# A change to a kernel

A Trainium2 kernel in raw Bass. Each change is traced through the code before it is run; then its result is given, and at the end why.

## The inputs

From the reference program:

~~~python
D_MODEL = 2048
BATCH = 1
SEQ = 512
DEPTH = 1
DEC_BATCH = 8
DEC_SEQ = 4
PAST_LEN = 4096
PAGE_SIZE = 128
D_MIX = D_MODEL
D_POOL = D_MIX // 2
POOL_WINDOWS = (2, 4, 8, 16)
POOL_GROUP = D_POOL // len(POOL_WINDOWS)
MAX_WIN = max(POOL_WINDOWS)
POOL_STATE = MAX_WIN - 1
D_SGU = D_MIX - D_POOL
SGU_HEADS = 8
SGU_HEAD_DIM = D_SGU // SGU_HEADS
CHUNK = 128
D_IN = D_POOL + 2 * D_SGU
MEM_LEN = 256
MEM_HEADS = 4
MEM_HEAD_DIM = D_MODEL // MEM_HEADS
PEER_HEADS = 8
PEER_N_KEYS = 128
PEER_N_EXPERTS = PEER_N_KEYS * PEER_N_KEYS
PEER_QUERY_DIM = 256
PEER_HALF = PEER_QUERY_DIM // 2
PEER_TOPK = 16
PEER_BLOCK = 128
ALPHA = (2.0 * DEPTH) ** 0.25
BETA = (8.0 * DEPTH) ** -0.25
LN_EPS = 1e-5
kernel_name = "hybrid_pool_sgu_peer_mem_decode_step"
_drawn_inputs = setup_inputs
def setup_inputs(seed: int = 0) -> dict:
    key = jax.random.key(seed)
    ks = jax.random.split(key, 32)
    def nrm(k, shape, scale=1.0):
        return jax.random.normal(k, shape, dtype=jnp.float32) * scale
    L, D = DEPTH, D_MODEL
    return {
        'x_prompt': nrm(ks[0], (BATCH, SEQ, D)),
        'x_sample': nrm(ks[1], (DEC_BATCH, DEC_SEQ, D)),
        'mem_prompt': nrm(ks[2], (BATCH, MEM_LEN, D)),
        'cache_pool': nrm(ks[3], (L, DEC_BATCH, POOL_STATE, D_POOL)),
        'cache_mem_k': nrm(ks[4], (L, DEC_BATCH, MEM_LEN, MEM_HEADS, MEM_HEAD_DIM)),
        'cache_mem_v': nrm(ks[5], (L, DEC_BATCH, MEM_LEN, MEM_HEADS, MEM_HEAD_DIM), BETA),
        'w_in': nrm(ks[6], (L, D, D_IN), D ** -0.5),
        'pool_w': nrm(ks[7], (L, len(POOL_WINDOWS), POOL_GROUP, POOL_GROUP), POOL_GROUP ** -0.5),
        'pool_scale': 1.0 + nrm(ks[8], (L, D_POOL), 0.02),
        'sgu_ln_g': 1.0 + nrm(ks[9], (L, D_SGU), 0.02),
        'sgu_ln_b': nrm(ks[10], (L, D_SGU), 0.02),
        'sgu_w': nrm(ks[11], (L, SGU_HEADS, CHUNK, CHUNK), CHUNK ** -0.5),
        'sgu_b': 1.0 + nrm(ks[12], (L, SGU_HEADS, CHUNK), 0.02),
        'w_out': nrm(ks[13], (L, D_MIX, D), BETA * D_MIX ** -0.5),
        'ln1_g': 1.0 + nrm(ks[14], (L, D), 0.02),
        'ln1_b': nrm(ks[15], (L, D), 0.02),
        'w_mq': nrm(ks[16], (L, D, D), D ** -0.5),
        'w_mk': nrm(ks[17], (L, D, D), D ** -0.5),
        'w_mv': nrm(ks[18], (L, D, D), BETA * D ** -0.5),
        'w_mo': nrm(ks[19], (L, D, D), BETA * D ** -0.5),
        'ln2_g': 1.0 + nrm(ks[20], (L, D), 0.02),
        'ln2_b': nrm(ks[21], (L, D), 0.02),
        'peer_wq': nrm(ks[22], (L, D, PEER_HEADS * PEER_QUERY_DIM), D ** -0.5),
        'peer_subkeys': nrm(ks[23], (L, 2, PEER_N_KEYS, PEER_HALF), PEER_HALF ** -0.5),
        'peer_u': nrm(ks[24], (L, PEER_N_EXPERTS, D), D ** -0.5),
        'peer_v': nrm(ks[25], (L, PEER_N_EXPERTS, D), BETA),
        'ln3_g': 1.0 + nrm(ks[26], (L, D), 0.02),
        'ln3_b': nrm(ks[27], (L, D), 0.02),
    }
def setup_inputs(seed=0):
    import zlib
    import numpy as np
    out = dict(_drawn_inputs(seed))
    spreads = {}
    factors = {'sgu_ln_g': 7.86,
     'sgu_ln_b': 8.426,
     'sgu_b': 2.792,
     'ln3_g': 24.166,
     'ln3_b': 23.602,
     'pool_scale': 3.002}
    for name, (base, spread) in spreads.items():
        noise = np.random.default_rng([zlib.crc32(name.encode()), seed]).standard_normal(out[name].shape)
        drawn = base * np.exp(spread * noise) if base else spread * noise
        out[name] = __import__('jax').numpy.asarray(drawn.astype(out[name].dtype))
    for name, factor in factors.items():
        out[name] = (out[name] * factor).astype(out[name].dtype)
    return out
~~~

## The kernel

This version passes the check below. Parts that the changes do not touch are left out, as marked.

~~~python
from contextlib import ExitStack
import concourse.bass as bass
from concourse import mybir
ALU = mybir.AluOpType
ACT = mybir.ActivationFunctionType
AX = mybir.AxisListType
F32 = mybir.dt.float32
FR = mybir.dt.float32r
U32 = mybir.dt.uint32
P = 128
D = 2048
KC = D // P
SEQ = 512
NT = SEQ // P
DB, DS = 8, 4
NS = DB * DS
T = SEQ + NS
HT = T // 2
D_POOL = 1024
PC = D_POOL // P
WINDOWS = (2, 4, 8, 16)
STATE = 15
SH = 8
# ... lines 24 to 29 left out
S = P
# ... lines 31 to 45 left out
MK0, MV0, V0, U0, A0, WO0, MQ0, MO0, WQ0, NPANEL = 0, 16, 32, 40, 48, 56, 72, 88, 104, 120
BASE = 16512
XB = KC * T * 4
H_HI, H_LO, Y_HI, Y_LO = (BASE + n * XB for n in range(4))
RAW = BASE + 4 * XB
W_HI = RAW + 2 * D * 4
W_LO = W_HI + 2 * D * 4
CST = W_LO + 2 * D * 4
TMP = CST + 2368
TOP = 229344
def program(nc, a, o):
    ctx = ExitStack()
    with ctx:
        def at(name, offset, shape, dt=F32):
            size = 4
            for s in shape[1:]:
                size *= s
            assert offset + size <= TOP, name
            return nc.alloc_sbuf_tensor_at(name, shape, dt, offset=offset)
        def sem(name):
            return ctx.enter_context(nc.semaphore(name))
        h_hi = at("h_hi", H_HI, [P, KC, T], FR)
        h_lo = at("h_lo", H_LO, [P, KC, T], FR)
        r = at("r", H_HI, [P, KC, T])
        y_hi = at("y_hi", Y_HI, [P, KC, T], FR)
        y_lo = at("y_lo", Y_LO, [P, KC, T], FR)
        raw = at("raw", RAW, [P, 2, KC, P])
        w_hi = at("w_hi", W_HI, [P, 2, KC, P], FR)
        w_lo = at("w_lo", W_LO, [P, 2, KC, P], FR)
        ident = at("ident", CST, [P, P])
# ... lines 76 to 81 left out
        pscale = at("pscale", CST + 1984, [P, PC])
        inv_n = at("inv_n", CST + 2016, [P, 4, 16])
# ... lines 84 to 89 left out
        pp = [ctx.enter_context(nc.psum_tensor(f"pp{i}", [P, 2, 512], F32)) for i in range(2)]
        pt2 = ctx.enter_context(nc.psum_tensor("pt", [P, 2, 512], F32))
        pt = [pt2[:, i, :] for i in range(2)]
        pl = ctx.enter_context(nc.psum_tensor("pl", [P, 2, 512], F32))
# ... lines 94 to 106 left out
        lo_ready = sem("lo_ready")
        panel_done = sem("panel_done")
        evacuated = sem("evacuated")
# ... lines 110 to 140 left out
        sgu_norm, norm1, norm2 = Norm(0, 0, 8), Norm(1, 8, 16, 3), Norm(2, 24, 16, 3)
        block = ctx.enter_context(nc.Block())
        def pe_panel(pe, u, x_hi, x_lo, first=False, n=T):
            s = u[1]
            pe.wait_ge(lo_ready, u[0] + 1)
            if not first:
                pe.wait_ge(evacuated, u[0] - 1)
            parts = [(0, 0, HT), (1, HT, T)] if n == T else [(0, 0, n)]
            for k in range(KC):
                for w, x in ((w_hi, x_hi), (w_hi, x_lo), (w_lo, x_hi)):
                    for b, t0, t1 in parts:
                        last = nc.tensor.matmul(pp[s][:, b, 0:t1 - t0], w[:, s, k, :], x[:, k, t0:t1],
                                                start=(k == 0 and w is w_hi and x is x_hi),
                                                stop=(k == KC - 1 and w is w_lo))
            last.then_inc(panel_done, 1)
        def act_split(act, u, first=False):
            s = u[1]
            act.wait_ge(raw_in[s], u[2])
            if not first:
                act.wait_ge(panel_done, u[0] - 1)
            nc.scalar.activation(w_hi[:, s], raw[:, s], ACT.Copy).then_inc(hi_ready, 1)
        def dve_split(dve, u):
            s = u[1]
            dve.wait_ge(hi_ready, u[0] + 1)
            nc.vector.tensor_tensor(w_lo[:, s], raw[:, s], w_hi[:, s].bitcast(F32),
                                    ALU.subtract).then_inc(lo_ready, 1)
        def num(u):
            return (u, u % 2, 16 * (u // 2 + 1))
# ... lines 169 to 171 left out
        def pairs(eng, u0, n, body, skip_first=0, skip_last=0, issued=0):
# ... lines 173 to 181 left out
        def act_norm(act, nm, gain, bias, buf, hi_out=None, after=None):
            nm.wait(act, "mu", 1)
            nc.scalar.activation(mu[:, :, :], pl[:, :, 0:HT], ACT.Copy).then_inc(nsem["mu_out"], 1)
# ... lines 185 to 191 left out
        def act_apply(act, nm, gain, bias, hi_out=None, after=None):
            nm.wait(act, "veps", 1)
            nc.scalar.activation(rs[:, :, :], rs[:, :, :], ACT.Sqrt).then_inc(nsem["std"], 1)
            for c in range(nm.n + 1):
                if c < nm.n:
# ... lines 197 to 199 left out
                    nc.scalar.activation(ya[:, c % nm.slots, :], yt[:, c % 2, :], ACT.Identity,
                                         scale=gain[:, c:c + 1], bias=bias[:, c:c + 1]).then_inc(nsem["ya"], 1)
                if hi_out is not None and c >= 1:
                    nm.wait(act, "ya", c)
                    nc.scalar.activation(hi_out[:, c - 1, :], ya[:, (c - 1) % nm.slots, :], ACT.Copy).then_inc(nsem["hi"], 1)
# ... lines 205 to 208 left out
        def dve_norm(dve, nm, buf, lo_out=None, hi=None, after=None):
            nm.wait(dve, "mu_out", 1)
            for c in range(nm.n):
                nc.vector.tensor_tensor(buf[:, c, :], buf[:, c, :], flat(mu[:, :, :]), ALU.subtract).then_inc(nsem["xc"], 1)
            nm.wait(dve, "var", nm.n)
            nc.vector.tensor_scalar(rs[:, :, :], pl[:, :, 0:HT], EPS, None, ALU.add).then_inc(nsem["veps"], 1)
            dve_apply(dve, nm, buf, lo_out, hi, after)
        def dve_apply(dve, nm, buf, lo_out=None, hi=None, after=None, less=None):
# ... lines 217 to 219 left out
            for c in range(nm.n + 2):
# ... lines 221 to 227 left out
                if lo_out is not None and c >= 2:
                    k = c - 2
                    nm.wait(dve, "hi", k + 1)
                    nc.vector.tensor_tensor(lo_out[:, k, :], ya[:, k % nm.slots, :], hi[:, k, :].bitcast(F32),
                                            ALU.subtract).then_inc(nsem["used"], 1)
                if after is not None:
                    after(c)
        def act_shift(act, k):
            act.wait_ge(shift_done, k)
            nc.scalar.activation(mu[:, :, :], pl[:, :, 0:HT], ACT.Copy, scale=float(KC)).then_inc(shift_out, 1)
        def act_square(act, nm, c, slot, buf=r, squares=sq):
# ... lines 239 to 243 left out
        def act_summed(act, u0, nm, split):
            def body(u, c):
                split(u)
                if isinstance(u[0], int) and c == 1:
                    act_shift(act, nm.k)
                elif isinstance(u[0], int) and c == 2:
                    act_square(act, nm, 0, 0)
                    act_square(act, nm, 1, 1)
                elif not isinstance(u[0], int) or c >= 3:
                    act_square(act, nm, c - 1, 1 - u[1])
            pairs(act, u0, KC, body, skip_first=4)
            act_square(act, nm, KC - 1, 1)
            act_split(act, num(u0 + KC + 1))
            act_mean(act, nm)
        def act_mean(act, nm):
            nm.wait(act, "mu", 1)
            nc.scalar.activation(mu[:, :, :], pl[:, :, 0:HT], ACT.Copy).then_inc(nsem["mu_out"], 1)
        def dve_less_shift(nm, c, buf=r):
            nc.vector.tensor_tensor(buf[:, c, :], buf[:, c, :], flat(mu[:, :, :]), ALU.subtract).then_inc(nsem["xc"], 1)
# ... lines 263 to 270 left out
        def pool_less_mean(pool, nm, buf=r):
            nm.wait(pool, "mu_out", 1)
            for c in range(KC):
                nc.gpsimd.tensor_tensor(buf[:, c, :], buf[:, c, :], flat(mu[:, :, :]), ALU.subtract).then_inc(less_mu, 1)
# ... lines 275 to 281 left out
        NG = KC // 4
        def row_views(m, part):
            _, rn, hi, lo, t0 = row_tiles[m // NG]
# ... lines 285 to 289 left out
        kv_bank = [pt[0][:, :], pt[1][:, :]] + [pp[x][:, y, :] for x in range(2) for y in range(2)] + \
                  [pl[:, y, :] for y in range(2)]
        vt = at("vt", Y_HI, [P, SH, T])
        st = at("st", Y_HI + SH * T * 4, [P, SH, T])
        sgu_bias = at("sgu_bias", Y_LO, [P, SH, P])
        ws_t = at("ws_t", Y_LO + 8192, [P, SH, P])
        ws_s = at("ws_s", Y_LO + 12288, [NS, SH, NS])
        vns = at("vns", Y_LO + 13312, [NS, SH, P])
        vn = at("vn", TMP + 8 * 2176, [P, 2, NT, P])
        ug = at("ug", TMP, [P, 2, T])
        yf = at("yf", TMP + 2 * 2176, [P, 2, T])
        vn_ready, s_done, st_ready = sem("vn_ready"), sem("s_done"), sem("st_ready")
        y_ready, ysp_hi, ysp_lo = sem("y_ready"), sem("ysp_hi"), sem("ysp_lo")
        ep = at("ep", TMP, [P, 2, 16 + SEQ])
        es = at("es", TMP + 4224, [P, 2, DB, 20])
        fa = at("fa", TMP + 5504, [P, 2, 16 + SEQ])
        fas = at("fas", TMP + 5504 + 4224, [P, 2, DB, 20])
# ... lines 307 to 313 stand in the diff
        pw_in = sem("pw_in")
        ep_ready, es_ready, at_done, an_ready, an_out = (sem("ep_ready"), sem("es_ready"), sem("at_done"),
                                                         sem("an_ready"), sem("an_out"))
        d_ready, pm_done, yp_ready, pp_hi, pp_lo = (sem("d_ready"), sem("pm_done"), sem("yp_ready"),
                                                    sem("pp_hi"), sem("pp_lo"))
        state_out = sem("state_out")
        qt = at("qt", Y_HI, [P, KC, T])
        kv = at("kv", Y_LO, [P, 2, MT, D])
        kr_hi = [at(f"kr_hi{n}", (RAW, RAW + 8192, W_HI + 8192)[n], [P, 4, MEM], FR) for n in range(3)]
        kr_lo = [at(f"kr_lo{n}", (RAW, RAW + 8192, W_HI + 8192)[n] + 4096, [P, 4, MEM], FR) for n in range(3)]
        qs = at("qs", W_LO + 8192, [P, 2, KC, 2, NS], FR)
# ... lines 325 to 327 left out
        vs_lo = at("vs_lo", Y_LO, [P, 2, MT, D], FR)
        pw2 = at("pw2", Y_LO + 32768, [P, MT, AH, 2, NS], FR)
# ... lines 330 to 462 left out
        def _(sp):
            def rows_load(n):
                src, rn = row_tiles[n][:2]
# ... lines 466 to 647 left out
        def _(pe):
            mm, turn = nc.tensor.matmul, nc.tensor.transpose
            pe.wait_ge(ident_ready, 3)
            def row_turns(n):
                pe.wait_ge(row_in[row_slot[n]], 16 * row_use[n])
                rn = row_tiles[n][1]
                for g in range(NG):
# ... lines 655 to 657 left out
                    if n == MT:
                        pe.wait_ge(evacuated, 16 + 2 * (g + 1))
# ... lines 660 to 664 left out
            def memory_rows(st, k):
                u = 16 * st + k
                pe.wait_ge(lo_ready, u + 1)
                for bank in range(8):
                    m, g = bank // 4, bank % 4
                    if st == 1 and k == 0:
                        pe.wait_ge(evacuated, 2 * (bank + 1))
# ... lines 672 to 675 left out
                last.then_inc(panel_done, 1)
# ... lines 677 to 684 left out
            pe.wait_ge(evacuated, V0)
            for g in range(8):
# ... lines 687 to 690 left out
                for x in range(2):
                    for m in range(MT):
                        c = 2 * g + x
                        last = turn(kv_bank[g % 4][:, (2 * x + m) * P:(2 * x + m + 1) * P],
                                    kv_nat[0][:, m, c * P:(c + 1) * P], ident[:, :])
                last.then_inc(kvt_done, 1)
            def stats(nm, c, slot, start=False, stop=False, buf=r, squares=sq):
                nm.wait(pe, "sq", c + 1)
                for b in range(2):
                    mm(pl[:, b, 0:HT], mean16[:, :], buf[:, c, b * HT:(b + 1) * HT], start=start, stop=stop)
                for b in range(2):
                    last = mm(pt[b][:, 0:HT], mean16[:, :], squares[:, slot, b, :], start=start, stop=stop)
                    if stop and b == 0:
                        last.then_inc(nsem["mu"], 1)
                last.then_inc(nsem["var"], 1)
            def shift_of(buf):
# ... lines 707 to 714 stand in the diff
                pe_panel(pe, num(u0 + 2), y_hi, y_lo)
                stats(nm, 0, 0, start=True)
                stats(nm, 1, 1)
                pe_panel(pe, num(u0 + 3), y_hi, y_lo)
                stats(nm, 2, 0)
                with pe.Fori(2, KC // 2) as i:
                    for d in range(2):
                        pe_panel(pe, in_loop(u0, i, d), y_hi, y_lo)
                        stats(nm, i * 2 + (d - 1), 1 - d)
                stats(nm, KC - 1, 1, stop=True)
            def first_two(u0, nm):
                pe.wait_ge(lo_ready, u0 + 2)
                pe.wait_ge(evacuated, u0)
                for k in range(KC):
                    nm.wait(pe, "used", k + 1)
                    for s in range(2):
# ... lines 731 to 735 left out
                        if k == KC - 1:
                            last.then_inc(panel_done, 1)
            def summed(u0, n, x_hi, x_lo, buf, nm):
                def sums_of(u, c, start=False, stop=False):
                    pe.wait_ge(evacuated, u + 1)
# ... lines 741 to 750 left out
                sums_of(u0 + n - 1, n - 1, stop=True).then_inc(nsem["mu"], 1)
# ... lines 752 to 764 left out
            pe.wait_ge(ws_sin, 16 * DB)
            for h in range(SH + 1):
                if h < SH:
# ... lines 768 to 770 left out
                    for t in range(NT):
                        turn(pt[0][:, t * P:(t + 1) * P], ya[:, h % 2, t * P:(t + 1) * P], ident[:, :])
                    turn(pt[1][0:NS, 0:P], ya[:, h % 2, SEQ:T], ident[:, :]).then_inc(nsem["used"], 1)
                if h >= 1:
                    k = h - 1
                    pe.wait_ge(vn_ready, h)
                    if k >= 2:
                        pe.wait_ge(st_ready, k - 1)
                    for t in range(NT):
                        mm(pp[k % 2][:, 0, t * P:(t + 1) * P], vn[:, k % 2, t, :], ws_t[:, k, :], start=True, stop=True)
                    mm(pp[k % 2][:, 1, 0:NS], vns[:, k, :], ws_s[:, k, :], start=True, stop=True).then_inc(s_done, 1)
# ... lines 782 to 814 stand in the diff
                b, h = n // AH, n % AH
                if h == 0:
                    pe.wait_ge(kv_in[b % 2], 16 * (b // 2 + 1))
                if n >= 2:
                    pe.wait_ge(kr_d, n - 1)
                out = (pt2, pl)[n % 2]
                for c in range(4):
                    for m in range(MT):
                        last = turn(out[:, c // 2, (c % 2) * MEM + m * P:(c % 2) * MEM + (m + 1) * P],
                                    kv[:, b % 2, m, (4 * h + c) * P:(4 * h + c + 1) * P], ident[:, :])
                last.then_inc(kr_tr, 1)
# ... lines 826 to 837 left out
            pe.wait_ge(evacuated, MO0)
# ... lines 839 to 875 left out
            def sample_unit(u):
                b, m = u // MT, u % MT
                pe.wait_ge(window_ready, DB + u + 1)
# ... lines 879 to 918 left out
            pe.wait_ge(pw_in, 80)
            def select_scores(u, s, first=False):
                pe.wait_ge(evacuated, u + 1)
# ... lines 922 to 925 left out
                mm(pl[0:NS, 1, 0:P], q2[:, s, SEQ:T], sub_t[:, s, :], start=True, stop=True).then_inc(sc_done, 1)
# ... lines 927 to 938 left out
            def sparse_rows(x):
                sample = x > 4
                g, rn, t0 = (x - 1) % 4, NS if sample else S, SEQ if sample else 0
# ... lines 942 to 948 left out
            def column(i, d, gate=None):
                start = isinstance(i, int) and i == 0
                if start:
                    pe.wait_ge(evacuated, NPANEL - 1)
# ... lines 953 to 977 left out
            for x in range(3):
                src = gw if x == 2 else ij[:, x]
# ... lines 980 to 1022 left out
        def _(act):
            f = nc.scalar.activation
            def next_split(u):
                if isinstance(u[0], int):
                    act_split(act, num(u[0] + 1), first=u[0] + 1 < 2)
                else:
                    v = u[0] + 1
                    act_split(act, (v, 1 - u[1], u[2] + 16 * u[1]))
            def panel(use, split=True):
                def body(u, c):
                    if split:
                        next_split(u)
                    act.wait_ge(panel_done, u[0] + 1)
                    use(u, c)
                return body
            def rows_out(n):
                for m in range(n * NG, (n + 1) * NG):
                    act.wait_ge(tr_done, m + 1)
                    ps, hi = row_views(m, 0)
                    f(hi, ps, ACT.Copy).then_inc(tr_hi, 1)
# ... lines 1043 to 1045 left out
            for st in range(2):
                pairs(act, 16 * st, 16, lambda u, c: next_split(u), skip_first=2 if st == 0 else 0)
                act.wait_ge(panel_done, 16 * (st + 1))
                for bank in range(8):
                    for half in range(2):
                        c0 = bank % 4 * 512 + half * MEM
                        f(kv_nat[st][:, bank // 4, c0:c0 + MEM], kv_bank[bank][:, half * MEM:(half + 1) * MEM], ACT.Copy)\
                            .then_inc(evacuated, 1)
            for n in range(MT, len(row_tiles)):
                rows_out(n)
            for g in range(8):
                act.wait_ge(kvt_done, g + 1)
                f(k_t[:, 2 * g:2 * g + 2, :], kv_bank[g % 4].rearrange("p (c m) -> p c m", c=2), ACT.Copy).then_inc(kvn_ready, 1)
            def vt_use(u, c):
                f(vt[:, c, :].rearrange("p (b t) -> p b t", b=2), pp[u[1]][:, :, 0:HT],
                  ACT.Gelu_apprx_tanh).then_inc(evacuated, 1)
            act.wait_ge(nat_stored[1], 16)
            pairs(act, V0, 8, panel(vt_use))
            act.wait_ge(nat_stored[0], 16)
            act.wait_ge(kt_stored, 16)
            act.wait_ge(const_in, 16 * 7)
            act_norm(act, sgu_norm, sln_g, sln_b, vt)
            def u_use(u, c):
                if not isinstance(u[0], int) or c >= 2:
                    act.wait_ge(y_ready, c - 1)
                f(ug[:, u[1], :].rearrange("p (b t) -> p b t", b=2), pp[u[1]][:, :, 0:HT],
                  ACT.Gelu_apprx_tanh).then_inc(evacuated, 1)
                act.wait_ge(y_ready, c + 1)
# ... lines 1074 to 1089 stand in the diff
                else:
# ... lines 1091 to 1116 stand in the diff
                f(qt[:, c, :].rearrange("p (b t) -> p b t", b=2), pp[u[1]][:, :, 0:HT], ACT.Copy).then_inc(evacuated, 1)
            panel(q_use, split=False)(num(MQ0), 0)
            pairs(act, MQ0, 14, panel(q_use), skip_first=2, issued=1)
            panel(q_use)(num(MQ0 + 14), 14)
            panel(q_use, split=False)(num(MQ0 + 15), 15)
            for n in range(DB * AH):
                act.wait_ge(kr_tr, n + 1)
                if n >= 3:
                    act.wait_ge(ks_done, n - 2)
                else:
                    act.wait_ge(panel_done, MO0)
                f(kr_hi[n % 3][:, :, :], (pt2, pl)[n % 2][:, :, :].rearrange("p x (c m) -> p (x c) m", c=2), ACT.Copy)\
                    .then_inc(kr_a, 1)
            act.wait_ge(ks_done, DB * AH)
            for x in range(2):
                f(s_two[:, x, :].rearrange("p (y m) -> p y m", y=2), pp[x][0:2 * NS, :, 0:MEM], ACT.Copy).then_inc(two_ready, 1)
# ... lines 1133 to 1136 left out
            def sample_probs():
                act.wait_ge(ss_tr, 1)
                f(pts[:, :, :], pt[0][:, 0:AH * MT * NS].rearrange("p (m t) -> p m t", t=NS), ACT.Copy).then_inc(ss_pt, 1)
            def value_hi(u):
# ... lines 1141 to 1144 left out
                f(vs_hi[:, m, :], kv[:, b % 2, m, :], ACT.Copy).then_inc(vs_h, 1)
# ... lines 1146 to 1152 left out
            def prompt_probs(n):
                act.wait_ge(ps_tr, n + 1)
                f(ptt[n // 2][:, :, n % 2 * 2 * P:(n % 2 + 1) * 2 * P], pt[n % 2][:, :].rearrange("p (m t) -> p m t", m=MT),
                  ACT.Copy).then_inc(ps_pt, 1)
# ... lines 1157 to 1167 left out
            act.wait_ge(sv_done, DB * MT)
            f(v_two[:, 0:HD].rearrange("p (x n) -> p x n", x=2), pp[1][0:2 * NS, :, :], ACT.Copy).then_inc(two_ready, 1)
            for c in range(KC):
                act.wait_ge(pv_done, c + 1)
                f(y_hi[:, c, 0:SEQ], pl[:, c % 2, :], ACT.Copy).then_inc(po_hi, 1)
                if c == 1:
                    act.wait_ge(folded_two, 2)
                    f(y_hi[:, :, SEQ:T], pp[1][:, 1, :].rearrange("p (c t) -> p c t", c=KC), ACT.Copy).then_inc(so_hi, 1)
# ... lines 1176 to 1185 left out
            def wq_use(u, c):
                if not isinstance(u[0], int) or c >= 2:
                    act.wait_ge(sc_done, c - 1)
                f(q2[:, u[1], :].rearrange("p (b t) -> p b t", b=2), pp[u[1]][:, :, 0:HT], ACT.Copy).then_inc(evacuated, 1)
# ... lines 1190 to 1195 left out
            def rows_hi(i, d, h, used=None):
# ... lines 1197 to 1199 left out
                f(ut_hi[:, d, 8 * h:8 * h + 8, :], u_raw[:, d, h * HD:(h + 1) * HD].rearrange("p (c i) -> p c i", c=8),
                  ACT.Copy).then_inc(t_hi, 1)
            def gelu(i, d):
# ... lines 1203 to 1205 left out
                f(fg[:, d, :], pp[0][:, d, 0:N], ACT.Gelu_apprx_tanh).then_inc(ge_done, 1)
            def column(i, d, gate=None):
                first = isinstance(i, int) and i == 0 and d == 0
                for g in range(4):
                    if g % 2 == 0:
                        if first:
                            act.wait_ge(panel_done, NPANEL)
# ... lines 1213 to 1215 left out
                    if gate is not None:
                        n, t0 = group(gate, g)
# ... lines 1218 to 1220 left out
                        f(gs[:, gate[0] % 2, :, bass.ds(t0, 4)].rearrange("p i t -> p t i"),
                          pt[g % 2][:, :].rearrange("p (t i) -> p t i", t=4), ACT.Copy).then_inc(g_out, 1)
                gelu(i, d)
                if isinstance(i, int) and 1 <= 2 * i + d <= 8:
# ... lines 1225 to 1228 left out
                    f(dst[0:rn, q0:q0 + 4, :], pt[x % 2][0:rn, :].rearrange("p (c n) -> p c n", c=4),
                      ACT.Copy).then_inc(xr_out, 1)
            f(ident_r[:, :], ident[:, :], ACT.Copy).then_inc(xr_out, 1)
# ... lines 1232 to 1244 left out
            for x in range(3):
                act.wait_ge(ijt_done, x + 1)
                f(ijt[:, x, :], ijt_bank[x][:, 0:N], ACT.Copy).then_inc(ijt_out, 1)
# ... lines 1248 to 1251 left out
            def gated_gelu(q, d):
# ... lines 1253 to 1255 left out
                f(fs[:, d, :], pp[0][:, d % 2, 0:N], ACT.Gelu_apprx_tanh).then_inc(ge_done, 1)
# ... lines 1257 to 1278 left out
            def v_split(s, j, e):
# ... lines 1280 to 1291 left out
                f(v_hi[:, d, :], v_raw[:, d, :], ACT.Copy).then_inc(hi_done, 1)
            def p_split(s, j, e):
                if e % 4 == 0:
                    act.wait_ge(p_in[e // 4], j * 16 + 16 * (s * NK // 8 + 1))
                f(p_hi[:, e % 4, :], p_f[e // 4][:, e % 4, :], ACT.Copy).then_inc(hi_done, 1)
# ... lines 1297 to 1319 left out
            def row_square(t, src):
# ... lines 1321 to 1325 left out
                f(dst, src, ACT.Square, bias=rst[0:n, t, 3:4], accum_out=rst[0:n, t, 4:5]).then_inc(ln_act, 1)
# ... lines 1327 to 1360 left out
        def _(dve):
            tt, ts, stt, copy = (nc.vector.tensor_tensor, nc.vector.tensor_scalar,
                                 nc.vector.scalar_tensor_tensor, nc.vector.tensor_copy)
            def split_next(u):
                dve_split(dve, (u[0] + 1, 1 - u[1], None))
# ... lines 1366 to 1370 left out
            def rows_lo_out(n):
                for m in range(n * NG, (n + 1) * NG):
                    dve.wait_ge(tr_hi, m + 1)
                    ps, hi = row_views(m, 0)
                    _, lo = row_views(m, 1)
                    tt(lo, ps, hi.bitcast(F32), ALU.subtract).then_inc(tr_free, 1)
# ... lines 1377 to 1383 left out
            def gate_of_head(c):
                if 1 <= c <= SH:
# ... lines 1386 to 1390 left out
                    copy(vns[:, h, :], pt[1][0:NS, 0:P]).then_inc(vn_ready, 1)
                if c >= 2:
                    h = c - 2
                    dve.wait_ge(s_done, h + 1)
                    tt(st[:, h, 0:SEQ].rearrange("p (t i) -> p t i", t=NT),
                       pp[h % 2][:, 0, :].rearrange("p (t i) -> p t i", t=NT),
                       sgu_bias[:, h:h + 1, :].to_broadcast([P, NT, P]), ALU.add)
                    tt(st[:, h, SEQ:T].rearrange("p (b i) -> p b i", b=DB),
                       pp[h % 2][:, 1, 0:NS].rearrange("p (b i) -> p b i", b=DB),
                       sgu_bias[:, h:h + 1, 0:DS].to_broadcast([P, DB, DS]), ALU.add).then_inc(st_ready, 1)
            dve.wait_ge(side_in, 32)
            dve_norm(dve, sgu_norm, vt, after=gate_of_head)
            def u_use(u, c):
                split_next(u)
                dve.wait_ge(evacuated, u[0] + 1)
                if not isinstance(u[0], int) or c >= 2:
                    dve.wait_ge(ysp_hi, c - 1)
                tt(yf[:, u[1], :], ug[:, u[1], :], st[:, c, :], ALU.mult).then_inc(y_ready, 1)
                dve.wait_ge(ysp_hi, c + 1)
# ... lines 1410 to 1419 stand in the diff
                step, n = 1, 0
                while step < w:
                    dst, dsts = ((fa, fas), (fb, fbs))[n % 2]
                    lo = 2 * step - 1
                    tt(dst[:, :, lo:], src[:, :, lo:], src[:, :, lo - step:16 + SEQ - step], ALU.add)
                    tt(dsts[:, :, :, lo:], srcs[:, :, :, lo:], srcs[:, :, :, lo - step:20 - step], ALU.add)
# ... lines 1426 to 1445 stand in the diff
                tt(yt[:, u[1], :], h_hi[:, c, :].bitcast(F32), h_lo[:, c, :].bitcast(F32), ALU.add)
                dve.drain()
                stt(r[:, c, :].rearrange("p (b t) -> p b t", b=2), yt[:, u[1], :].rearrange("p (b t) -> p b t", b=2),
                    ALPHA, pp[u[1]][:, :, 0:HT], ALU.mult, ALU.add).then_inc(evacuated, 1)
                dve.drain()
                if isinstance(u[0], int) and c == 1:
                    dve.wait_ge(shift_out, nm.k)
                    dve_less_shift(nm, 0)
                if not isinstance(u[0], int) or c >= 1:
                    dve_less_shift(nm, c)
            def residual_norm(u0, nm, less):
                pairs(dve, u0, KC, lambda u, c: residual(nm, u, c), skip_first=2)
                dve_split(dve, num(u0 + KC + 1))
                dve_variance(dve, nm)
                dve_apply(dve, nm, r, h_lo, h_hi, less=less)
            dve.drain()
            residual_norm(WO0, norm1, 0)
            pairs(dve, MQ0, 14, lambda u, c: split_next(u), skip_first=2, issued=1)
            split_next(num(MQ0 + 14))
            def query_window(b):
# ... lines 1466 to 1471 left out
                tt(qs[:, b % 2, :, 1, DS * b:DS * (b + 1)], q_b, qs[:, b % 2, :, 0, DS * b:DS * (b + 1)].bitcast(F32),
                   ALU.subtract).then_inc(window_ready, 1)
            tt(fold2[:, :], ident[0:2 * NS, 0:NS], ident[0:2 * NS, NS:2 * NS], ALU.add)
            dve.wait_ge(pool_made, 6)
            dve.wait_ge(evacuated, MO0)
            for b in range(2):
                query_window(b)
            for n in range(DB * AH):
# ... lines 1480 to 1484 left out
                tt(kr_lo[n % 3][:, :, :], (pt2, pl)[n % 2][:, :, :].rearrange("p x (c m) -> p (x c) m", c=2),
                   kr_hi[n % 3][:, :, :].bitcast(F32), ALU.subtract).then_inc(kr_d, 1)
# ... lines 1487 to 1489 left out
            ts(smx[:, 1, :], smx[:, 0, :], -ASCALE, None, ALU.mult).then_inc(ss_max, 1)
            def sample_norm():
# ... lines 1492 to 1494 left out
                tt(ssm[:, :, :], ssm[:, :, :], smx[:, 3, :].rearrange("p (h m) -> p h m", m=1).to_broadcast([NS, AH, MEM]),
                   ALU.mult).then_inc(ss_p, 1)
            def prob_window(u):
# ... lines 1498 to 1504 left out
                tt(pw2[:, m, :, 1, DS * b:DS * (b + 1)], p_b, pw2[:, m, :, 0, DS * b:DS * (b + 1)].bitcast(F32),
                   ALU.subtract).then_inc(window_ready, 1)
            def value_lo(u):
                dve.wait_ge(vs_h, u + 1)
                b, m = u // MT, u % MT
                tt(vs_lo[:, b % 2, m, :], kv[:, b % 2, m, :], vs_hi[:, m, :].bitcast(F32), ALU.subtract).then_inc(vs_l, 1)
            def prompt_max(n):
# ... lines 1512 to 1516 left out
                ts(pst[:, n % 2, 1, :], pst[:, n % 2, 0, :], -ASCALE, None, ALU.mult).then_inc(ps_max, 1)
            def prompt_norm(n):
# ... lines 1519 to 1521 left out
                tt(pr[n % 2][:, :, :], pr[n % 2][:, :, :],
                   pst[:, n % 2, 3, :].rearrange("p (x m) -> p x m", m=1).to_broadcast([P, 2, MEM]), ALU.mult).then_inc(ps_p, 1)
# ... lines 1524 to 1539 left out
            dve.wait_ge(sv_done, DB * MT)
            copy(v_two[:, HD:D].rearrange("p (x n) -> p x n", x=2), pl[0:2 * NS, :, :]).then_inc(two_ready, 1)
            for c in range(KC):
                dve.wait_ge(po_hi, c + 1)
                tt(y_lo[:, c, 0:SEQ], pl[:, c % 2, :], y_hi[:, c, 0:SEQ].bitcast(F32), ALU.subtract).then_inc(po_lo, 1)
                if c == 10:
                    dve_split(dve, num(MO0))
                if c == 1:
                    dve.wait_ge(so_hi, 1)
                    tt(y_lo[:, :, SEQ:T], pp[1][:, 1, :].rearrange("p (c t) -> p c t", c=KC), y_hi[:, :, SEQ:T].bitcast(F32),
                       ALU.subtract).then_inc(so_lo, 1)
# ... lines 1551 to 1712 left out
            def add_out(c):
                dve.wait_ge(vd_done, c + 1)
                stt(r[:, c, S:S + N], r[:, c, S:S + N], ALPHA, acc_bank(c), ALU.mult, ALU.add).then_inc(acc_done, 1)
# ... lines 1716 to 1738 left out
            def mean_of(t, n, parts):
# ... lines 1740 to 1744 left out
                ts(x[:, 3:4], x[:, 0:1], -1.0 / D, None, ALU.mult).then_inc(ln_dve, 1)
            def var_of(t, n):
                dve.wait_ge(ln_act, ACT_LN[f"sq{t}"])
                ts(rst[0:n, t, 5:6], rst[0:n, t, 4:5], 1.0 / D, EPS, ALU.mult, ALU.add).then_inc(ln_dve, 1)
# ... lines 1749 to 1753 left out
            def row_bias(t, n, x, bias):
                dve.drain()
                stt(x, x, rst[0:n, t, 6:7], bias, ALU.mult, ALU.add).then_inc(row_ready, 1)
# ... lines 1757 to 1761 left out
            def add_fold(k):
# ... lines 1763 to 1765 left out
                tt(xs_r[0:NS], xs_r[0:NS], by_chunk(fold[k][0:NS, :]), ALU.add).then_inc(folded, 1)
# ... lines 1767 to 1814 left out
        def _(pool):
            g = nc.gpsimd
            g.memset(ident[:, :], 0.0).then_inc(const_ready, 1)
# ... lines 1818 to 1833 left out
            pool.dma_start(o["ps"][0][:, 0:STATE - DS, :], a["cache_pool"][0][:, DS:STATE, :]).then_inc(state_out, 16)
            for k in range(2):
                pool.wait_ge(evacuated, 16 * (k + 1))
# ... lines 1837 to 1840 left out
            pool.dma_start(sgu_bias[:, :, :], a["sgu_b"][0:1].to_broadcast([P, SH, P])).then_inc(side_in, 16)
# ... lines 1842 to 1845 left out
            g.affine_select(out=ws_t[:, :, :], in_=ws_t[:, :, :], compare_op=ALU.is_ge, fill=0.0, base=0,
                            pattern=[[0, SH], [1, P]], channel_multiplier=-1).then_inc(pool_made, 1)
            pool.wait_ge(pool_made, 2)
            for b in range(DB):
                pool.dma_start(ws_s[DS * b:DS * (b + 1), :, DS * b:DS * (b + 1)], ws_t[0:DS, :, 0:DS])\
                    .then_inc(ws_sin, 16)
            pool.wait_ge(vn_ready, SH)
            pool.dma_start(o["vs"][0].rearrange("b s d -> (b s) d"), vns[:, :, :].rearrange("p h d -> p (h d)"))\
                .then_inc(state_out, 16)
            pool.wait_ge(st_ready, SH)
            pool.dma_start(cpn[:, :], a["cache_pool"][0].rearrange("b s d -> (b s) d")).then_inc(side_in, 16)
            pool.wait_ge(state_out, 32)
            pool.wait_ge(ysp_lo, SH)
# ... lines 1859 to 1873 stand in the diff
                for b in range(DB):
                    pool.dma_start(o["ps"][0, b, STATE - DS:STATE, cs],
                                   an[STATE + DS * b:STATE + DS * (b + 1)].rearrange("p c n -> p (c n)"))\
                        .then_inc(an_out, 16)
            pool.wait_ge(an_out, 16 * 4 * (DB + 1))
            pool_less_mean(pool, norm1)
            pool.wait_ge(panel_done, MO0)
            g.memset(qs[:, :, :, :, :].bitcast(F32), 0.0).then_inc(pool_made, 1)
            g.memset(pw2[:, :, :, :, :].bitcast(F32), 0.0).then_inc(pool_made, 1)
            pool_less_mean(pool, norm2)
            pool.wait_ge(panel_done, WQ0)
            pool.dma_start(sub_t[:, :, :], a["subkeys_t"]).then_inc(pw_in, 16)
# ... lines 1886 to 1946 left out
            for dst, src in ((row_g, a["ln3_g"]), (row_b, a["ln3_b"])):
                pool.dma_start(dst[:, :], src[0:1].to_broadcast([P, D])).then_inc(tail_in, 16)
# ... lines 1949 to 1977 left out
~~~

## The check

Each version is built for the chip and then run in the instruction-level simulator with its race detector on. The run must end, and the outputs must be finite and agree with the reference within bounds. A version can fail by a data race, a semaphore race, a deadlock, NaN or inf, wrong values, a read of memory that it has not written, or a refusal by the build. The simulator fills memory that was never written with NaN and refuses most reads of bytes that still belong to an earlier tile.

## Change 1, to the kernel above

~~~diff
--- before.py
+++ after.py
@@ -307,7 +307,10 @@
         fb = at("fb", TMP + 11008, [P, 2, 16 + SEQ])
         fbs = at("fbs", TMP + 11008 + 4224, [P, 2, DB, 20])
         yp = at("yp", TMP + 11008, [P, 2, T])
-        dp = at("dp", TMP + 16512, [P, 2, T])
+        dp0 = at("dp0", TMP + 16512, [P, 2, T])
+        dp1 = at("dp1", Y_LO + 4 * T * 4, [P, 2, T])
+        dp3 = at("dp3", Y_HI, [P, 2, KC, T])[:, :, 6, :]
+        dp = [dp0, dp1, dp0, dp3]
         an = at("an", TMP + 20864, [STATE + NS, 2, P])
         cpn = at("cpn", Y_HI + 6 * T * 4, [DB * STATE, D_POOL])
         pw = at("pw", Y_LO + 7 * T * 4, [P, 2, 256])
@@ -707,8 +710,8 @@
                 for b in range(2):
                     last = mm(pl[:, b, 0:HT], mean16[:, :], buf[:, 0, b * HT:(b + 1) * HT], start=True, stop=True)
                 last.then_inc(shift_done, 1)
-            def squared(u0, nm):
-                for c in range(2):
+            def squared(u0, nm, begun=0):
+                for c in range(begun, 2):
                     pe_panel(pe, num(u0 + c), y_hi, y_lo)
                 pe.wait_ge(evacuated, u0 + 1)
                 shift_of(r)
@@ -782,33 +785,58 @@
             pe.wait_ge(st_ready, SH)
             pairs(pe, U0, 8, lambda u, c: pe_panel(pe, u, h_hi, h_lo))
             pe.wait_ge(side_in, 48)
-            for c in range(2):
-                pe_panel(pe, num(A0 + c), h_hi, h_lo)
-            for g in range(4):
+            def state_turns(g):
                 pe.wait_ge(evacuated, A0 + 2 * g + 2)
                 if g >= 1:
+                    pe.wait_ge(an_ready, g)
+                for c in range(2):
+                    turn(pl[:, c, HT:HT + DB * STATE], cpn[:, (2 * g + c) * P:(2 * g + c + 1) * P],
+                         ident[0:DB * STATE, 0:DB * STATE])
+                    last = turn(pt2[0:STATE + NS, c, HT:HT + P], dp[g][:, c, SEQ - STATE:T], ident[:, :])
+                last.then_inc(at_done, 1)
+            def group_mix(g):
+                pe.wait_ge(d_ready, g + 1)
+                pe.wait_ge(pw_in, 16 * (g + 1))
+                if g >= 1:
                     pe.wait_ge(yp_ready, 2 * g)
-                for c in range(2):
-                    turn(pt[0][:, c * P:c * P + DB * STATE], cpn[:, (2 * g + c) * P:(2 * g + c + 1) * P],
-                         ident[0:DB * STATE, 0:DB * STATE])
-                    last = turn(pt[1][0:STATE + NS, c * P:(c + 1) * P], dp[:, c, SEQ - STATE:T], ident[:, :])
-                last.then_inc(at_done, 1)
-                if g < 3:
-                    for c in range(2, 4):
-                        pe_panel(pe, num(A0 + 2 * g + c), h_hi, h_lo)
-                pe.wait_ge(d_ready, g + 1)
-                pe.wait_ge(an_ready, g + 1)
-                pe.wait_ge(pw_in, 16 * (g + 1))
                 for c in range(2):
                     for b in range(2):
                         out = pl[:, b, 0:HT] if c == 0 else pt[b][:, 0:HT]
                         for k in range(2):
-                            last = mm(out, pw[:, k, c * P:(c + 1) * P], dp[:, k, b * HT:(b + 1) * HT],
+                            last = mm(out, pw[:, k, c * P:(c + 1) * P], dp[g][:, k, b * HT:(b + 1) * HT],
                                       start=(k == 0), stop=(k == 1))
                 last.then_inc(pm_done, 1)
+            for c in range(2):
+                pe_panel(pe, num(A0 + c), h_hi, h_lo)
+            state_turns(0)
+            for g in range(3):
+                for c in range(2, 4):
+                    pe_panel(pe, num(A0 + 2 * g + c), h_hi, h_lo)
+                group_mix(g)
+                state_turns(g + 1)
+            def out_part(s, ks, first=False, last=False):
+                for k in ks:
+                    for w, x in ((w_hi, y_hi), (w_hi, y_lo), (w_lo, y_hi)):
+                        for b in range(2):
+                            one = mm(pp[s][:, b, 0:HT], w[:, s, k, :], x[:, k, b * HT:(b + 1) * HT],
+                                     start=(first and k == ks[0] and w is w_hi and x is y_hi),
+                                     stop=(last and k == ks[-1] and w is w_lo))
+                if last:
+                    one.then_inc(panel_done, 1)
+            pe.wait_ge(ysp_lo, SH)
+            pe.wait_ge(lo_ready, WO0 + 1)
+            pe.wait_ge(pp_lo, 4)
+            out_part(0, list(range(8, 16)) + list(range(4)), first=True)
+            pe.wait_ge(lo_ready, WO0 + 2)
+            out_part(1, range(8, 16), first=True)
+            group_mix(3)
+            pe.wait_ge(pp_lo, 6)
+            out_part(0, range(4, 6))
+            out_part(1, range(4))
             pe.wait_ge(pp_lo, 8)
-            pe.wait_ge(ysp_lo, 8)
-            squared(WO0, norm1)
+            out_part(0, range(6, 8), last=True)
+            out_part(1, range(4, 8), last=True)
+            squared(WO0, norm1, begun=2)
             first_two(MQ0, norm1)
             pairs(pe, MQ0, 16, lambda u, c: pe_panel(pe, u, h_hi, h_lo), skip_first=2, issued=2)
             def cache_turn(n):
@@ -1074,16 +1102,27 @@
                 f(y_hi[:, c + SH, :], yf[:, u[1], :], ACT.Copy).then_inc(ysp_hi, 1)
             act.wait_ge(st_ready, SH)
             pairs(act, U0, 8, panel(u_use), skip_first=2)
+            def mixed_out(g):
+                act.wait_ge(pm_done, g + 1)
+                f(yp[:, 0, :].rearrange("p (b t) -> p b t", b=2), pl[:, :, 0:HT], ACT.Copy,
+                  scale=pscale[:, 2 * g:2 * g + 1]).then_inc(yp_ready, 1)
+                f(yp[:, 1, :].rearrange("p (b t) -> p b t", b=2), pt2[:, :, 0:HT], ACT.Copy,
+                  scale=pscale[:, 2 * g + 1:2 * g + 2]).then_inc(yp_ready, 1)
+                for c in range(2):
+                    act.wait_ge(yp_ready, 2 * g + c + 1)
+                    f(y_hi[:, 2 * g + c, :], yp[:, c, :], ACT.Copy).then_inc(pp_hi, 1)
             for g in range(4):
                 for c in range(2):
-                    def a_use(u, _, c=c):
-                        if g == 0 and c == 0:
-                            act.wait_ge(ysp_lo, SH)
-                        if g >= 1:
-                            act.wait_ge(pm_done, g)
-                        f(dp[:, c, :].rearrange("p (b t) -> p b t", b=2), pp[u[1]][:, :, 0:HT], ACT.Copy)\
-                            .then_inc(evacuated, 1)
-                    panel(a_use, split=(g == 0 or c == 1))(num(A0 + 2 * g + c), 0)
+                    act.wait_ge(panel_done, A0 + 2 * g + c + 1)
+                    if g == 0 and c == 0:
+                        act.wait_ge(ysp_lo, SH)
+                    if g == 2:
+                        act.wait_ge(pm_done, 1)
+                    f(dp[g][:, c, :].rearrange("p (b t) -> p b t", b=2), pp[c][:, :, 0:HT], ACT.Copy)\
+                        .then_inc(evacuated, 1)
+                    act_split(act, num(A0 + 2 * g + c + 2))
+                if g >= 1:
+                    mixed_out(g - 1)
                 act.wait_ge(at_done, g + 1)
                 if g == 0:
                     act.wait_ge(pool_made, 4)
@@ -1091,26 +1130,10 @@
                     act.wait_ge(d_ready, g)
                     act.wait_ge(an_out, 16 * (DB + 1) * g)
                 for c in range(2):
-                    last = f(es[:, c, :, 1:16], pt[0][:, c * P:c * P + DB * STATE].rearrange("p (b s) -> p b s", b=DB),
-                             ACT.Copy)
+                    last = f(es[:, c, :, 1:16], pl[:, c, HT:HT + DB * STATE].rearrange("p (b s) -> p b s", b=DB), ACT.Copy)
                 last.then_inc(es_ready, 1)
-                f(an[:, :, :], pt[1][0:STATE + NS, 0:2 * P].rearrange("p (c n) -> p c n", c=2), ACT.Copy)\
-                    .then_inc(an_ready, 1)
-                if g < 3:
-                    act_split(act, num(A0 + 2 * g + 3))
-                act.wait_ge(pm_done, g + 1)
-                for c in range(2):
-                    if c == 0:
-                        f(yp[:, 0, :].rearrange("p (b t) -> p b t", b=2), pl[:, :, 0:HT], ACT.Copy,
-                          scale=pscale[:, 2 * g:2 * g + 1]).then_inc(yp_ready, 1)
-                    else:
-                        for b in range(2):
-                            last = f(yp[:, 1, b * HT:(b + 1) * HT], pt[b][:, 0:HT], ACT.Copy,
-                                     scale=pscale[:, 2 * g + 1:2 * g + 2])
-                        last.then_inc(yp_ready, 1)
-                for c in range(2):
-                    act.wait_ge(yp_ready, 2 * g + c + 1)
-                    f(y_hi[:, 2 * g + c, :], yp[:, c, :], ACT.Copy).then_inc(pp_hi, 1)
+                f(an[:, :, :], pt2[0:STATE + NS, :, HT:HT + P], ACT.Copy).then_inc(an_ready, 1)
+            mixed_out(3)
             act_summed(act, WO0, norm1, next_split)
             act_apply(act, norm1, ln_g[:, 0, :], ln_b[:, 0, :], h_hi)
             def q_use(u, c):
@@ -1410,10 +1433,19 @@
                 tt(y_lo[:, c + SH, :], yf[:, u[1], :], y_hi[:, c + SH, :].bitcast(F32), ALU.subtract).then_inc(ysp_lo, 1)
             dve.drain()
             pairs(dve, U0, 8, u_use, skip_first=2)
+            def mixed_lo(g):
+                for c in range(2):
+                    dve.wait_ge(pp_hi, 2 * g + c + 1)
+                    if g == 3 and c == 1:
+                        dve.wait_ge(pm_done, 4)
+                    tt(y_lo[:, 2 * g + c, :], yp[:, c, :], y_hi[:, 2 * g + c, :].bitcast(F32), ALU.subtract)\
+                        .then_inc(pp_lo, 1)
             for g, w in enumerate(WINDOWS):
-                if g == 0:
-                    split_next(num(A0))
-                split_next(num(A0 + 2 * g + 1))
+                for c in range(2):
+                    dve_split(dve, num(A0 + 2 * g + c + 2))
+                if g >= 1:
+                    mixed_lo(g - 1)
+                d_g = dp[g]
                 dve.wait_ge(ep_ready, g + 1)
                 dve.wait_ge(es_ready, g + 1)
                 src, srcs = ep, es
@@ -1426,20 +1458,13 @@
                     dve.drain()
                     src, srcs, step, n = dst, dsts, 2 * step, n + 1
                 for c in range(2):
-                    stt(dp[:, c, SEQ:T].rearrange("p (b s) -> p b s", b=DB), srcs[:, c, :, 16:20], 1.0 / w,
+                    stt(d_g[:, c, SEQ:T].rearrange("p (b s) -> p b s", b=DB), srcs[:, c, :, 16:20], 1.0 / w,
                         es[:, c, :, 16:20], ALU.mult, ALU.subtract)
-                stt(dp[:, :, 16:SEQ], src[:, :, 32:], 1.0 / w, ep[:, :, 32:], ALU.mult, ALU.subtract)
-                tt(dp[:, :, 0:16], src[:, :, 16:32], inv_n[:, g:g + 1, :].to_broadcast([P, 2, 16]), ALU.mult)
+                stt(d_g[:, :, 16:SEQ], src[:, :, 32:], 1.0 / w, ep[:, :, 32:], ALU.mult, ALU.subtract)
+                tt(d_g[:, :, 0:16], src[:, :, 16:32], inv_n[:, g:g + 1, :].to_broadcast([P, 2, 16]), ALU.mult)
                 dve.drain()
-                tt(dp[:, :, 0:16], dp[:, :, 0:16], ep[:, :, 16:32], ALU.subtract).then_inc(d_ready, 1)
-                if g < 3:
-                    split_next(num(A0 + 2 * g + 2))
-                for c in range(2):
-                    dve.wait_ge(pp_hi, 2 * g + c + 1)
-                    if g == 3 and c == 1:
-                        dve.wait_ge(pm_done, 4)
-                    tt(y_lo[:, 2 * g + c, :], yp[:, c, :], y_hi[:, 2 * g + c, :].bitcast(F32), ALU.subtract)\
-                        .then_inc(pp_lo, 1)
+                tt(d_g[:, :, 0:16], d_g[:, :, 0:16], ep[:, :, 16:32], ALU.subtract).then_inc(d_ready, 1)
+            mixed_lo(3)
             def residual(nm, u, c):
                 split_next(u)
                 dve.wait_ge(panel_done, u[0] + 1)
@@ -1859,15 +1884,17 @@
             g.memset(ep[:, :, 0:16], 0.0).then_inc(pool_made, 1)
             g.memset(es[:, :, :, 0:1], 0.0).then_inc(pool_made, 1)
             for n in range(4):
-                if n >= 1:
-                    pool.wait_ge(pm_done, n)
-                pool.dma_start(pw[:, :, :], a["pool_w"][0, n].rearrange("(k p) d -> p k d", p=P)).then_inc(pw_in, 16)
+                if n == 0:
+                    pool.dma_start(pw[:, :, :], a["pool_w"][0, n].rearrange("(k p) d -> p k d", p=P)).then_inc(pw_in, 16)
                 pool.wait_ge(evacuated, A0 + 2 * n + 2)
                 if n >= 1:
                     pool.wait_ge(d_ready, n)
-                g.tensor_copy(ep[:, :, 16:], dp[:, :, 0:SEQ])
-                g.tensor_copy(es[:, :, :, 16:20], dp[:, :, SEQ:T].rearrange("p c (b s) -> p c b s", b=DB))\
+                g.tensor_copy(ep[:, :, 16:], dp[n][:, :, 0:SEQ])
+                g.tensor_copy(es[:, :, :, 16:20], dp[n][:, :, SEQ:T].rearrange("p c (b s) -> p c b s", b=DB))\
                     .then_inc(ep_ready, 1)
+                if n >= 1:
+                    pool.wait_ge(pm_done, n)
+                    pool.dma_start(pw[:, :, :], a["pool_w"][0, n].rearrange("(k p) d -> p k d", p=P)).then_inc(pw_in, 16)
                 pool.wait_ge(an_ready, n + 1)
                 cs = slice(2 * n * P, 2 * (n + 1) * P)
                 pool.dma_start(o["pp"][0, 0, :, cs], an[0:STATE].rearrange("p c n -> p (c n)")).then_inc(an_out, 16)
~~~

### Trace

1. The hunks in order.
 - Allocation: `dp` becomes a list: `dp0` at TMP+16512, `dp1` at Y_LO+4·T·4, `dp3` as chunk 6 of two strided [KC, T] halves at Y_HI.
 - `squared` gains `begun`.
 - PE: `state_turns`, `group_mix`, `out_part`; state turns move to columns HT.. of `pl` and `pt2`; the WO0 panels 0 and 1 are split by chunk.
 - ACT: `mixed_out`, new `act_split` placement, `es` and `an` read from `pl`/`pt2`.
 - DVE: `mixed_lo`, `dve_split` placement, `d_g`.
 - Pool: the `pw` load moves after the `ep`/`es` copies.

2. Sizes. T=544, HT=272, XB=16·544·4=34816. `dp0` takes 4352 bytes, TMP+16512 to TMP+20864, where `an` starts, as before. `dp1` is Y_LO+8704 to 13056, chunks 4 and 5 of `y_lo`. `dp3` is `at("dp3", Y_HI, [P, 2, KC, T])`, 2·34816 bytes, reaching Y_LO+34816: half 0 chunk 6 is `y_hi` chunk 6, half 1 chunk 6 is `y_lo` chunk 6 (Y_LO+13056 to 15232). `pw` is at Y_LO+7·2176=15232, 2·256·4=2048 bytes, ending 17280 inside chunk 7. `cpn` is at Y_HI+13056, D_POOL·4=4096 bytes: `y_hi` chunk 6 and most of chunk 7 (13056 to 17152).

3. Does `dp3` half 0 overlay `cpn`? Yes: both start at Y_HI+13056. Writer of `dp3` half 0: ACT at g=3, c=0, after `act.wait_ge(panel_done, A0 + 7)`. Readers of `cpn`: the turns of every `state_turns(g)`, taking columns 2g·128 to (2g+2)·128. `state_turns(3)` reads columns 768 to 1024, bytes 3072 to 4096 of `cpn`, i.e. Y_HI+16128 to 17152. `dp3[:,0]` covers bytes 0 to 2176, columns 0 to 543. Columns 512 to 767 belong to g=2, so `state_turns(2)` must be over before the write. `state_turns(2)` is issued on PE after `group_mix(1)` and before panels A0+6, A0+7. Panel A0+6 increments `panel_done` to A0+7 after those turns, and matmuls complete in program order. Closed: the write follows the turns of group 2, and the group 3 turns read disjoint bytes.

4. `dp1` overlays `y_lo` chunks 4, 5 (Y_LO+8704 to 13056). Residents there: `sgu_bias` Y_LO to 4096; `ws_t` 8192 to 12288; `ws_s` 12288 to 13312; `vns` 13312 to 17408. Written by ACT at g=1 after `ysp_lo` SH at g=0; `ws_t`, `ws_s` reads ended at `s_done`, before `st_ready` SH, which ACT awaited. `dp3` half 1 at 13056 to 15232 overlaps `vns`: its DMA out is covered by Pool's `state_out` 32 wait, which precedes Pool's `ep` work; ACT reaches g=3 through `at_done`, `d_ready` of earlier groups and thus Pool. Also `pw` at 15232 touches none of `dp3`. Closed.

5. Overwrites by the outputs. `mixed_out(g)` writes `y_hi` chunks 2g, 2g+1; `mixed_lo(g)` writes `y_lo`. `y_lo` chunks 4, 5 come from `mixed_lo(2)`, over `dp1`. `dp1` is last read by `group_mix(1)`, whose `pm_done` 2 precedes `mixed_out(1)`, earlier. `an` turns read `dp[1]` in `state_turns(1)`, before. `mixed_out(3)` writes `y_hi` 6 over `dp3` half 0 after `pm_done` 4, and 7 likewise; `cpn` was read by `state_turns(3)`, before `group_mix(3)` on PE. `mixed_lo(3)` c=0 writes `y_lo` 6 after `pp_hi` 7, which follows `pm_done` 4. Its Pool copies of `dp3` finished before `d_ready` 4. Closed.

6. `dp0` reuse at g=2: ACT waits `pm_done` 1 after `panel_done` A0+5. Pool's read of `dp0` preceded `ep_ready` 1, `d_ready` 1, then `group_mix(0)`. `state_turns(0)` preceded on PE. Closed.

7. PSUM banks. Is the `pl` bank shared by the `state_turns` columns 272 to 391 and `group_mix` output 0 to 271? 272+128=400 ≤ 512, fits. Conflict in time: `state_turns(g+1)` writes `pl` while ACT in `mixed_out(g)` reads `pl` and `pt2`. PE sequence: `group_mix(g)` raises `pm_done` g+1, then `state_turns(g+1)` waits `evacuated, A0+2g+4` and `an_ready` g+1. `mixed_out(g)` is in ACT iteration g+1, after the `evacuated` increments A0+2g+3 and A0+2g+4. For g=0: ACT iteration 1 raises `evacuated` to A0+4, then `act_split`, then `mixed_out(0)`: waits `pm_done` 1, reads `pl[:, :, 0:HT]`. PE after `group_mix(0)` waits `evacuated` A0+4, met, and `an_ready` 1, met in iteration 0. No wait on `yp_ready` stands in `state_turns`.

8. So can the turn into `pl[:, 0, 272:392]` run while ACT reads `pl[:, :, 0:272]`? `pm_done` 1 releases ACT; on PE the same matmul is followed at once by the turns of `state_turns(1)`, their waits possibly already met. Were they met earlier? `evacuated` A0+4 needs panels A0+2, A0+3, which PE issued before `group_mix(0)`; `group_mix(0)` waits `d_ready` 1, a chain of Pool and DVE work. Thus ACT's evacuation is usually done already. Nothing orders turns against the `yp` reads. The bytes differ, but bank and quadrants are the same; the Trainium skill's PSUM page says any two engines on one bank × quadrant collide even with disjoint columns, and asks for semaphores by bank.

9. Did the old code guard this? Old turns waited `yp_ready, 2 * g` before writing `pt`; the new code moved that wait into `group_mix`, after the turns. Old `pl` was likewise written only after it. The guard is lost for the turns.

10. The has_written aspect: a turn begins a new write in a bank with finished data; only bits are cleared, so values survive. Conversely `group_mix` writes `pl` while ACT reads `es`/`an`: `group_mix(g)` waits `d_ready` g+1, after `es_ready`; for `an`, ACT reads `pt2` after `es_ready`, and `group_mix(g)` has no wait on `an_ready` g+1 (old had `an_ready, g + 1`). `yp_ready 2g` was raised earlier in the same iteration. Pool raises `ep_ready` independently; DVE starts after `es_ready`, with several large adds before `d_ready`, so ACT's small `an` copy ends in time but is not ordered by a semaphore. A second unordered same-bank pair, at g=0 onwards: `pw_in` for n=0 is issued before, giving no order.

11. Remaining. `pw` load n waits `pm_done` n; PE `group_mix(n)` waits `pw_in` 16(n+1); no cycle: Pool's `an_ready` comes after. Deadlock check: ACT iteration 1 `mixed_out(0)` needs `pm_done` 1, which needs panels A0+2, A0+3, whose pp slots need `evacuated` A0+2, met; `lo_ready` from splits made in iteration 0 and by DVE before `ep_ready`. `act_split` of A0+8=WO0 and WO0+1 happen at g=3. `out_part(0)` covers 8..15 and 0..3, then 4, 5, then 6, 7; `start` only at `ks[0]`, `stop` at the last `ks`. `pp_lo` 4, 6, 8 match. `out_part` needs pp evacuated: `state_turns(3)` waits A0+8. `group_mix(3)` between uses `pl` and `pt2`, not `pp`. Closed.

12. Weighing: the turns of groups 1 to 3 write banks of `pl` and `pt2` that ACT reads in `mixed_out`, with both released by the same `pm_done` and no semaphore between; also the lost `an_ready` wait. The first is reachable on ordinary timing, nearly certain. The remaining uncertainty is whether the detector treats disjoint columns of a bank as a conflict; the skill's rule is by bank. Forecast: a PSUM conflict reported as a data race.

Verdict before the run: it fails with a data race (chance of passing: 24 in 100).

### Result

The version deadlocked.

~~~text
DeadlockException: Deadlock detected!
simulate(): machine quiescent with 10 timeline(s) still parked — deadlock:
  Core 0: ACT waits for PE, PE waits for DVE, DVE waits for ACT.
  The program has branches, so an instruction said to be still to come may never run.
  Core 0: ACT is stuck at I-10608 (Activation, kernel.py:1121): panel_done (Sem104) is 49 and must be >= 50. PE I-3612 (Matmult, kernel.py:152) would add 1, but comes 96 instructions after I-3516, where PE is stuck; 26 more instructions would add to it.
  Core 0: PE is stuck at I-3516 (EventSemaphore, just before kernel.py:152): lo_ready (Sem103) is 49 and must be >= 50. DVE I-13140 (TensorTensor, kernel.py:165) would add 1, but DVE is stuck at it; 36 more instructions would add to it.
  Core 0: DVE is stuck at I-13140 (TensorTensor, kernel.py:165): hi_ready (Sem102) is 50 and must be >= 51. ACT I-10611 (Activation, kernel.py:161) would add 1, but comes 2 instructions after I-10608, where ACT is stuck; 29 more instructions would add to it.
  Core 0: PL is stuck at I-18153 (TensorCopy, kernel.py:1892): evacuated (Sem105) is 49 and must be >= 50. ACT I-10608 (Activation, kernel.py:1121) would add 1, bu
~~~

## Trying a fix

PE waits before panel A0+1 = 49 for lo_ready 50. DVE, at 49, is already at panel 50 and needs hi_ready 51. ACT's 50th hi_ready came from panel 50, and ACT now needs panel_done 50. The U0 loops end by splitting panel 48; the new `num(A0 + 2 * g + c + 2)` starts at 50, in ACT and DVE alike. The change deleted both splits of 49. At the other end g=3 splits WO0+1, which `act_summed` and `residual` split again at c=0. The repair adds 49 and skips the repeats. Starting both loops one lower would not do: PE needs lo_ready WO0+2 before `group_mix(3)`, while ACT reaches `act_summed` only after `mixed_out(3)`. The message shows no PSUM fault, but the bank waits missed in trace steps 8 to 10 are restored too.

~~~diff
--- before.py
+++ after.py
@@ -790,4 +790,5 @@
                 if g >= 1:
                     pe.wait_ge(an_ready, g)
+                    pe.wait_ge(yp_ready, 2 * g)
                 for c in range(2):
                     turn(pl[:, c, HT:HT + DB * STATE], cpn[:, (2 * g + c) * P:(2 * g + c + 1) * P],
@@ -797,4 +798,5 @@
             def group_mix(g):
                 pe.wait_ge(d_ready, g + 1)
+                pe.wait_ge(an_ready, g + 1)
                 pe.wait_ge(pw_in, 16 * (g + 1))
                 if g >= 1:
@@ -1112,4 +1114,5 @@
                     act.wait_ge(yp_ready, 2 * g + c + 1)
                     f(y_hi[:, 2 * g + c, :], yp[:, c, :], ACT.Copy).then_inc(pp_hi, 1)
+            act_split(act, num(A0 + 1))
             for g in range(4):
                 for c in range(2):
@@ -1135,5 +1138,6 @@
                 f(an[:, :, :], pt2[0:STATE + NS, :, HT:HT + P], ACT.Copy).then_inc(an_ready, 1)
             mixed_out(3)
-            act_summed(act, WO0, norm1, next_split)
+            act_summed(act, WO0, norm1,
+                       lambda u: None if isinstance(u[0], int) and u[0] == WO0 else next_split(u))
             act_apply(act, norm1, ln_g[:, 0, :], ln_b[:, 0, :], h_hi)
             def q_use(u, c):
@@ -1441,4 +1445,5 @@
                     tt(y_lo[:, 2 * g + c, :], yp[:, c, :], y_hi[:, 2 * g + c, :].bitcast(F32), ALU.subtract)\
                         .then_inc(pp_lo, 1)
+            dve_split(dve, num(A0 + 1))
             for g, w in enumerate(WINDOWS):
                 for c in range(2):
@@ -1467,5 +1472,6 @@
             mixed_lo(3)
             def residual(nm, u, c):
-                split_next(u)
+                if not isinstance(u[0], int) or u[0] != WO0:
+                    split_next(u)
                 dve.wait_ge(panel_done, u[0] + 1)
                 tt(yt[:, u[1], :], h_hi[:, c, :].bitcast(F32), h_lo[:, c, :].bitcast(F32), ALU.add)
~~~

Both engines now split 49, then 50 to 57, then 58 onwards, each once, so hi_ready and lo_ready again equal the panel count. The added PE waits close no cycle: ACT raises yp_ready 2g after pm_done g, and an_ready g+1 after at_done g+1. The risk is the left-out `pairs` and raw loads, which likely keep the panel order, and a race over the overlaid `dp` tiles that the deadlock hid. Chance of passing: 80 in 100.

The patched version passed the check.

The run confirms that panels 49 to 57 and the WO0 phase now get the splits that the waits count. The patched version was not run on a chip. The patch cures the deadlock and keeps the change. The two PE waits follow the bank rule, but no run tested them alone, so their need is not proven. They give up the overlap of turns and mixes with ACT's reads, and make `group_mix`'s own `yp_ready` wait redundant.

## Why change 1 failed

The deciding rule comes from the code's semaphore counts: `pe_panel`, `act_split` and `dve_split` wait for counts that equal a panel's index plus a constant, so every panel must be split once, in order, on both engines. Before the change the four groups split panels 49 to 56 once each, and the first step of the WO0 phase split 57, so the counts stayed in step with the index.

A chip would hang too: no later increment can arrive, and the Trainium skill's page on debugging hangs names unsatisfiable semaphore waits as a cause.

The trace in hindsight. Step 11 went wrong: "`lo_ready` from splits made in iteration 0 and by DVE before `ep_ready`". It assumed that panels 49 onward were covered without listing their indices. The same step noted that WO0+1 is split at g=3 but missed that the next phase splits it again. The failing run stopped before that repeat, so this second fault is read from the code alone.

The bank sharing of steps 7 to 10 is in the code, as is the loss of both waits. The failing run parked PE before panel 49 and so never reached it; "nearly certain" in step 12 was not tested. The patched version keeps the shared banks and orders both pairs by semaphore: `state_turns` waits for `yp_ready`, and `group_mix` for `an_ready`. Its pass does not tell whether the detector would have reported them.

To carry over. When a change moves the producer calls of a software pipeline whose waits count by index, list the index made by each producer call from the last old one to the first in the next phase. Each index must appear exactly once, in order, on every engine that produces it.
